# A change to a kernel

A Trainium2 kernel in raw Bass. Each change is traced through the code before it is run; then its result is given, and at the end why.

## The inputs

From the reference program:

~~~python
D_MODEL = 1024
BATCH = 1
SEQ = 256
DEPTH = 1
N_MEM = 256
SB_HEADS = 8
SB_HEAD_DIM = 64
SB_WIDTH = SB_HEADS * SB_HEAD_DIM
ML_HEADS = 4
ML_HEAD_DIM = 128
ML_WIDTH = ML_HEADS * ML_HEAD_DIM
ML_CONV = 4
ML_CHUNK = 128
XA_HEADS = 4
XA_HEAD_DIM = 128
XA_WIDTH = XA_HEADS * XA_HEAD_DIM
N_BRANCH = 3
D_FF = 2816
FF_CONV = 3
Q_BLOCK = 128
EPS = 1e-6
IN_SIZES = (SB_WIDTH, SB_WIDTH, SB_WIDTH, ML_WIDTH, ML_WIDTH, ML_WIDTH, ML_WIDTH,
            ML_HEADS, ML_HEADS, XA_WIDTH, N_BRANCH * D_MODEL)
IN_TOTAL = sum(IN_SIZES)
DEPTH_2 = 2
MEM_LEN = 256
HG_HEADS = 8
HG_KDIM = 128
HG_VDIM = 128
HG_QK_W = HG_HEADS * HG_KDIM
HG_WIDTH = HG_HEADS * HG_VDIM
HG_CHUNK = 64
MLA_HEADS = 8
MLA_NOPE = 64
MLA_ROPE = 32
MLA_VDIM = 64
MLA_WIDTH = MLA_HEADS * MLA_VDIM
MLA_Q_RANK = 256
MLA_KV_RANK = 128
ROPE_THETA = 10000.0
MEM_HEADS = 4
MEM_HDIM = 128
MEM_WIDTH = MEM_HEADS * MEM_HDIM
MIX_WIDTH = HG_WIDTH + MLA_WIDTH + MEM_WIDTH
IN_WIDTH = sum(IN_SIZES_2)
RMS_EPS = 1e-6
def setup_inputs(seed=0):
    out = dict(first_inputs(seed))
    for name, value in second_inputs(seed + 1).items():
        if name != "x":
            out[name + "_2"] = value
    return out
def setup_inputs(seed=0):
    import zlib
    import numpy as np
    out = dict(_drawn_inputs(seed))
    spreads = {}
    factors = {'g_mix': 3.499,
     'ml_conv_b': 8.0,
     'ml_b_i': 64.0,
     'ml_g_out': 8.0,
     'g_mem': 8.0,
     'xa_g_q': 8.0,
     'xa_g_k': 8.0,
     'g_ffn': 3.784,
     'ff_conv_b': 7.596,
     'mem_2': 6.149,
     'hgrn_lb_logits_2': 4.042,
     'hgrn_out_norm_2': 8.0,
     'mla_q_norm_2': 8.0,
     'mla_kv_norm_2': 8.0,
     'w_mla_uq_2': 4.52,
     'w_mla_uk_2': 5.019,
     'w_mla_uv_2': 2.892,
     'w_mem_k_2': 6.875,
     'w_mem_v_2': 5.94}
    for name, (base, spread) in spreads.items():
        noise = np.random.default_rng([zlib.crc32(name.encode()), seed]).standard_normal(out[name].shape)
        drawn = base * np.exp(spread * noise) if base else spread * noise
        out[name] = __import__('jax').numpy.asarray(drawn.astype(out[name].dtype))
    for name, factor in factors.items():
        out[name] = (out[name] * factor).astype(out[name].dtype)
    return out
~~~

## The kernel

This version passes the check below. Parts that the changes do not touch are left out, as marked.

~~~python
import contextlib
import math
import numpy as np
import concourse.bass as bass
from concourse import mybir
F32 = mybir.dt.float32
F32R = mybir.dt.float32r
U32 = mybir.dt.uint32
I32 = mybir.dt.int32
ALU = mybir.AluOpType
ACT = mybir.ActivationFunctionType
AX = mybir.AxisListType
P = 128
SEQ, DM = 256, 1024
NB = SEQ // P
KT = DM // P
EPS, LN_EPS, NEG = 1e-6, 1e-5, -1e30
LAYERS = 2
# ... lines 19 to 23 left out
FT = D_FF // P
# ... lines 25 to 29 left out
HALVES = (64, 32, 16, 8, 4, 2, 1)
SMALL = HALVES[2:]
def constants():
# ... lines 33 to 56 left out
    at, n = {}, 0
    for name, a in parts.items():
        at[name] = (n, n + a.shape[1])
# ... lines 60 to 75 left out
def piece_dims(loads):
    return loads[0][1], sum(n for _, _, n, _ in loads)
def wide(w, col, n=512, row=0, rows=DM):
    return [piece(w, r, 2, col, n) for r in range(row, row + rows, 2 * P)]
def block1_groups(a):
    w = a["w_in"][0]
    o = {}
    at = 0
# ... lines 84 to 105 left out
def layer_groups(a, L):
    w = a["w_in_2"][L]
    o = {}
    at = 0
# ... lines 110 to 130 left out
SLOTS = 4
class Signals:
    def __init__(self, new):
# ... lines 134 to 139 left out
        self.mem_in = new("mem_in")
        self.mem2_in = new("mem2_in")
        self.rows_in = new("rows_in")
        self.ln_in = new("ln_in")
        self.out_done = new("out_done")
# ... lines 145 to 147 left out
        self.mixed = new("mixed")
# ... lines 149 to 151 left out
        self.tree_ok = new("tree_ok")
        self.lb_a = new("lb_a")
# ... lines 154 to 159 stand in the diff
        self.tr_hi = new("tr_hi")
        self.xa_ss = new("xa_ss")
# ... lines 162 to 205 left out
        self.ff_l = new("ff_l")
# ... lines 207 to 245 left out
        self.ln_v = new("ln_v")
        self.ln_r = new("ln_r")
        self.eps_ok = new("eps_ok")
        self.merged = new("merged")
STAGES1, STAGES2 = 8, 6
# ... lines 251 to 254 left out
def stack_kernel(nc, a, out):
    groups = [((None, name), ps) for name, ps in block1_groups(a)]
    for L in range(LAYERS):
        groups += [((L, name), ps) for name, ps in layer_groups(a, L)]
    place, first, shape, pieces = {}, {}, {}, []
    for g, (key, ps) in enumerate(groups):
# ... lines 261 to 264 left out
    for c, loads in enumerate(pieces):
# ... lines 266 to 268 left out
    with ctx:
# ... lines 270 to 274 left out
        act_hi = sb("act_hi", [P, KT, SEQ], F32R)
        act_lo = sb("act_lo", [P, KT, SEQ], F32R)
        y_hi = sb("y_hi", [P, FT, SEQ], F32R)
        y_lo = sb("y_lo", [P, FT, SEQ], F32R)
        tree = sb("tree_r", [P, NB, 1 + len(HALVES), P], F32R)
        X = sb("X", [P, NB, DM])
        const = sb("const", [P, CONST.shape[1]])
        cols1 = sb("cols1", [P, 8, KT])
# ... lines 283 to 289 left out
        stat = sb("stat", [P, 256])
        epsb = sb("epsb", [P, 2])
        posi = sb("posi", [P, NB], I32)
        turns = sb("turns", [P, NB * ROPE // 2], I32)
        arena = sb("arena", [P, 16384])
# ... lines 295 to 312 left out
        def over(v, n):
            return v.unsqueeze(1).to_broadcast([v.shape[0], n, *v.shape[1:]])
# ... lines 315 to 321 left out
            def link(ins):
                count[0] += 1
                ins.then_inc(sem, 1)
                eng.wait_ge(sem, count[0])
            return link
        def done(name, L):
            return s.w_used, first[L, name] + len(shape[L, name])
        def out_of(name, L):
            g = place[L, name]
            return evac[g % 2], g // 2 + 1
        def bank(name, L=None):
            return proj[place[L, name] % 2][:, :, :]
        def tiles(name, L=None):
            return bank(name, L).rearrange("p b (j t) -> p (b j) t", t=SEQ)
        def stage(n, L):
            return s.mixed, n if L is None else STAGES1 + STAGES2 * L + n
        def pieces_until(name, L):
            return min(first[L, name] + len(shape[L, name]) + SLOTS, len(pieces))
        MEM = ar(4096, NB, DM)
        XN = ar(6144, NB, DM)
        QK, QKV = ar(0, 16, P), ar(2048, NB, 512)
# ... lines 343 to 370 left out
        LNG, LNB = ar(12288, DM), ar(13312, DM)
# ... lines 372 to 374 left out
        MEM_hi, MEM_lo = y_hi[:, 14:22, :], y_lo[:, 14:22, :]
        STG8, STG44, STG10, STG16 = arena[0:8, 0:1024], arena[0:44, 1024:1536], arena[0:10, 1536:1664], arena[0:16, 1664:1792]
        TREE_IN = ar(12288, 2048)
        def halves(mul, u, i):
            l = 4 * (u % 2) + i
            half = P if l == 0 else HALVES[l - 1]
            heads = slice(u // 2 * 2, u // 2 * 2 + 2)
            z, q, k = (x.rearrange("p h t -> p (h t)").rearrange("p (n s x) -> p n s x", s=2, x=half)
                       for x in (HZ[u % 2][:, i, :, :], HQT[:, heads, :], HKT[:, heads, :]))
            mul(z[:, :, 0, :], z[:, :, 0, :], k[:, :, 0, :], ALU.mult)
            return mul(z[:, :, 1, :], z[:, :, 1, :], q[:, :, 1, :], ALU.mult)
        block = ctx.enter_context(nc.Block())
# ... lines 387 to 403 stand in the diff
            pool.dma_start(gout[:, :], a["ml_g_out"].rearrange("l h d -> l (h d)").to_broadcast([P, 512])).then_inc(s.rows_in, 16)
# ... lines 405 to 409 left out
            for L in range(LAYERS):
                if L + 1 < LAYERS:
                    pool.wait_ge(*(stage(8, None) if L == 0 else stage(STAGES2, L - 1)))
# ... lines 413 to 421 left out
                pool.dma_start(LNG[:, :], a["ln_g_2"][L:L + 1, :].to_broadcast([P, DM])).then_inc(s.ln_in, 16)
                pool.dma_start(LNB[:, :], a["ln_b_2"][L:L + 1, :].to_broadcast([P, DM])).then_inc(s.ln_in, 16)
# ... lines 424 to 438 stand in the diff
                    if ready is not None:
                        ready(seen + k)
                    wh = whi[slot][:, 0:k * cols].rearrange("p (k c) -> p k c", c=cols)
                    wl = wlo[slot][:, 0:k * cols].rearrange("p (k c) -> p k c", c=cols)
                    last = None
                    if name.rstrip("0123456789") in FEATURE_MAJOR:
                        for j in range(cols // P):
                            o = o_feature[:, j, :]
                            for i in range(k):
                                begin, end = seen + i == 0, seen + i == total - 1
                                wc = slice(j * P, (j + 1) * P)
                                mm(o, wh[:, i, wc], hi[:, k0 + i, :], start=begin and j % 2 == 0, stop=False, skip_group_check=True)
                                mm(o, wh[:, i, wc], lo[:, k0 + i, :], start=False, stop=False, skip_group_check=True)
                                last = mm(o, wl[:, i, wc], hi[:, k0 + i, :], start=False, stop=end, skip_group_check=True)
                    else:
                        for b in range(NB):
                            o = o_token[:, b, 0:cols]
                            tb = slice(b * P, (b + 1) * P)
                            for i in range(k):
                                begin, end = seen + i == 0, seen + i == total - 1
# ... lines 459 to 464 stand in the diff
            def turn(n, src, tile0=0):
                for k in range(tile0, tile0 + n):
                    for b in range(NB):
                        last = nc.tensor.transpose(mix[:, k // 2, (k % 2) * SEQ + b * P:(k % 2) * SEQ + (b + 1) * P], src(k, b), ident)
                    if k % 2 or k == tile0 + n - 1:
                        last.then_inc(s.tr_done, 1)
# ... lines 471 to 500 left out
                nc.tensor.transpose(mix[:, 1, v * 44:(v + 1) * 44], STG44[:, v * P:(v + 1) * P], ident[0:44, 0:44])
# ... lines 502 to 512 stand in the diff
            project("xaq", None, act_hi, act_lo)
            project("sbq", None, act_hi, act_lo)
            pe.wait_ge(s.xa_n, 1)
            for j in range(8):
                for b in range(NB):
                    last = nc.tensor.transpose(mix[:, j // 2, (j % 2) * SEQ + b * P:(j % 2) * SEQ + (b + 1) * P], QK[:, (j // 4) * 8 + b * 4 + j % 4, :], ident)
# ... lines 519 to 526 left out
            pe.wait_ge(*out_of("sbv", None))
            for grp, more in enumerate((("mlq", "mlk"), ("mlv", "mlo"))):
                if grp:
                    pe.wait_ge(s.sb_yl, 1)
                else:
                    pe.wait_ge(*stage(4, None))
# ... lines 533 to 553 left out
            pe.wait_ge(*stage(5, None))
# ... lines 555 to 580 left out
            pe.wait_ge(*out_of("mlv", None))
# ... lines 582 to 592 left out
            pe.wait_ge(*stage(6, None))
# ... lines 594 to 599 left out
            for c in range(2):
                project(f"out1{c}", None, y_hi, y_lo, 8)
            pe.wait_ge(s.mem2_ok, 1)
            project("memk", None, MEM_hi, MEM_lo)
            pe.wait_ge(s.merged, 4)
            turn(KT, lambda k, b: MERGED[:, b, k * P:(k + 1) * P])
            pe.wait_ge(*stage(7, None))
# ... lines 607 to 631 stand in the diff
                pe.wait_ge(*out_of("memq", L))
                attend_scores(lambda h: MQT[:, h, :], lambda h: MKT[:, h, :])
                project("ckv", L, act_hi, act_lo)
                attend_turn(1 + L, MP)
                project("mlag", L, act_hi, act_lo)
                attend_values(1 + L, lambda m, h: MV[:, m, h * P:(h + 1) * P], MPT)
                pe.wait_ge(*stage(2, L))
# ... lines 639 to 643 left out
                pe.wait_ge(*stage(3, L))
# ... lines 645 to 703 left out
                def products(u):
# ... lines 705 to 709 left out
                    Z = HZ[u % 2]
                    for hd in range(2):
                        h = 2 * pair + hd
                        if four == 0:
                            z = Z[:, 0, hd, :]
                            last = mm(mix[:, 2, hd * P:(hd + 1) * P], z[:, 0:P], z[:, P:SEQ], start=True, stop=True)
                            for b in range(NB):
                                z = Z[:, 1, hd, b * P:(b + 1) * P]
                                at = SEQ + (2 * hd + b) * 64
                                mm(mix[0:64, 2, at:at + 64], z[:, 0:64], z[:, 64:P], start=True, stop=True)
                                z, at = Z[:, 2, hd, b * P:(b + 1) * P], (2 * hd + b) * 32
                                for n in range(2):
                                    mm(mix[64 * n:64 * n + 32, 3, at:at + 32], z[:, 64 * n:64 * n + 32], z[:, 64 * n + 32:64 * n + 64], start=True, stop=True)
                        for l in ((3,) if four == 0 else (4, 5, 6, 7, 8)):
                            zk, zq = (Z[:, l % 4, hd, :],) * 2 if l < 8 else (HKT[:, h, :], HQT[:, h, :])
                            at_bank, at = (3, P) if l == 3 else (2, (l - 4) * P) if l < 8 else (3, 0)
# ... lines 726 to 745 left out
                    pe.wait_ge(s.hg_sq, 4 * L + n + 1)
                    mm(mix[:, n, :], ones, HSQ[:, 2 * n:2 * n + 2, :], start=True, stop=True).then_inc(s.hg_ss, 1)
# ... lines 748 to 755 stand in the diff
                layer(L)
        @block.scalar
        def _(act):
            fn = nc.scalar.activation
            split = [0]
            def split_until(n):
                while split[0] < n:
                    c = split[0]
                    slot = c % SLOTS
                    act.wait_ge(w_loaded[slot], loaded[c])
                    if c >= SLOTS:
                        act.wait_ge(s.w_used, c - SLOTS + 1)
                    w = dims[c][0] * dims[c][1]
                    fn(whi[slot][:, 0:w], raw[slot][:, 0:w], ACT.Copy).then_inc(s.w_hi, 1)
                    split[0] += 1
            def leave(name, L, dst, func=ACT.Copy):
                split_until(pieces_until(name, L))
                act.wait_ge(*done(name, L))
                if name.rstrip("0123456789") in FEATURE_MAJOR:
                    src = tiles(name, L)
                else:
                    src = bank(name, L)[:, :, 0:piece_dims(shape[L, name][0])[1]]
                fn(dst, src, func).then_inc(out_of(name, L)[0], 1)
# ... lines 779 to 794 stand in the diff
            def attend_exp(i, PB, scale):
                for h in range(4):
                    act.wait_ge(s.at_m, 4 * i + h + 1)
                    for b in range(NB):
                        n = 2 * h + b
                        fn(PB[:, n, :], mix[:, h, b * SEQ:(b + 1) * SEQ], ACT.Exp, bias=stat[:, 80 + n:81 + n], scale=scale,
                           accum_out=stat[:, 88 + n:89 + n]).then_inc(s.at_e, 1)
            def attend_turned(i, PT):
                for h in range(4):
                    act.wait_ge(s.at_t, 4 * i + h + 1)
                    fn(PT[:, 2 * h:2 * h + 2, :], mix[:, h, :].rearrange("p (m t) -> p m t", m=2), ACT.Copy).then_inc(s.at_tk, 1)
            def attend_out(i, PB, y0, gated):
                for n in range(2):
                    if gated:
                        act.wait_ge(s.at_g, 2 * (i - 1) + n + 1)
                        src = PB[:, 2 * n:2 * n + 2, :]
                    else:
                        act.wait_ge(s.at_y, 2 * i + n + 1)
                        src = mix[:, n, :].rearrange("p (h t) -> p h t", h=2)
                    fn(y_hi[:, y0 + 2 * n:y0 + 2 * n + 2, :], src, ACT.Copy).then_inc(s.at_yh, 1)
            link = links(act, s.act_chain)
            act.dma_start(const[:, 0:P], a["const"][:, 0:P]).then_inc(s.ident_in, 16)
            for v, src in enumerate((a["g_mix"][0], a["g_mem"][0], a["g_ffn"][0])):
                act.dma_start(STG8[:, v * P:(v + 1) * P], src.rearrange("(j p) -> j p", p=P)).then_inc(s.params, 16)
# ... lines 819 to 825 left out
            act.dma_start(STG10[1:2, :], a["xa_g_k"]).then_inc(s.params, 16)
            act.dma_start(STG10[2:4, :], a["hgrn_out_norm_2"]).then_inc(s.params, 16)
# ... lines 828 to 848 stand in the diff
            LBX = stat[:, 96:112]
            link(fn(stat[:, 112:128], LBX, ACT.Abs))
            link(fn(stat[:, 112:128], stat[:, 112:128], ACT.Exp, scale=-1.0))
            fn(stat[:, 112:128], stat[:, 112:128], ACT.Ln, bias=1.0).then_inc(s.lb_b, 1)
# ... lines 853 to 856 left out
            rsqrt(stat[:, 16:32], stat[:, 0:16], XA_D, EPS, None).then_inc(s.xa_r, 1)
            leave("sbq", None, SBQK[:, 0:4, :])
            for j in range(8):
                if j % 2 == 0:
                    act.wait_ge(s.xa_t, j // 2 + 1)
                fn(QKT[:, j, :], mix[:, j // 2, (j % 2) * SEQ:(j % 2 + 1) * SEQ], ACT.Copy, scale=cols3[:, j // 4:j // 4 + 1]).then_inc(s.xa_tk, 1)
# ... lines 863 to 867 left out
            act.wait_ge(*stage(4, None))
            for grp in range(2):
# ... lines 870 to 873 left out
                fn(SBA, z, ACT.Abs, scale=SB_D ** -0.5).then_inc(s.sb_a, 1)
                act.wait_ge(s.sb_a, grp + 1)
                link(fn(SBA, SBA, ACT.Exp, scale=-1.0))
                fn(SBA, SBA, ACT.Ln, bias=1.0).then_inc(s.sb_l, 1)
# ... lines 878 to 882 left out
                fn(SBA, SBB, ACT.Exp, scale=SB_D ** -0.5).then_inc(s.sb_x, 1)
# ... lines 884 to 888 left out
                fn(y_hi[:, 4 + 2 * grp:6 + 2 * grp, :], mix[:, 0, :].rearrange("p (j t) -> p j t", t=SEQ), ACT.Copy).then_inc(s.sb_yh, 1)
            split_until(pieces_until("if", None))
            act.wait_ge(*out_of("if", None))
# ... lines 892 to 895 left out
            fn(l8, l8, ACT.Ln, bias=1.0).then_inc(s.ml_ln, 1)
            def gate(br, c, before=None):
                if before is not None:
                    act.wait_ge(*out_of(f"out{before}{c}", None))
# ... lines 900 to 902 left out
            fn(ROWS[3][0:4, :], ROWS[2][0:4, :], ACT.Exp, scale=-1.0).then_inc(s.ml_em, 1)
# ... lines 904 to 907 left out
            fn(MLD, MLD, ACT.Exp).then_inc(s.ml_de, 1)
# ... lines 909 to 911 left out
            rsqrt(stat[:, 56:64], stat[:, 48:56], ML_D, EPS, None).then_inc(s.ml_r, 1)
# ... lines 913 to 915 left out
            act.wait_ge(*stage(6, None))
# ... lines 917 to 923 left out
            act.wait_ge(*out_of("out11", None))
            leave("memk", None, MKT)
            turned("merged", None, KT, act_hi, lambda k: 1.0)
            for c in range(2):
# ... lines 928 to 934 stand in the diff
                act.wait_ge(*out_of(f"up{c}", None))
                fn(FU[c % 2][:, 2:4, :], FU[c % 2][:, 2:4, :], ACT.Silu).then_inc(s.ff_s, 1)
            def hidden_upper(c):
                act.wait_ge(s.ff_m, c + 1)
                fn(y_hi[:, 2 * c:2 * c + 2, :], FG[c % 2], ACT.Copy).then_inc(s.ff_h, 1)
            for c in range(FT // 2):
# ... lines 941 to 944 left out
                act.wait_ge(*done(name, None))
                if c >= 2:
                    act.wait_ge(s.ff_m, c - 1)
                for j in range(4):
                    t = 2 * c + j % 2 + FT * (j // 2)
                    last = fn(FU[c % 2][:, j, :], tiles(name)[:, j, :], ACT.Identity, scale=cols2[:, 2, t:t + 1], bias=cols2[:, 3, t:t + 1])
                last.then_inc(s.ff_c, 1)
                if c:
# ... lines 953 to 963 stand in the diff
                attend_exp(1 + L, MP, XA_D ** -0.5)
                leave("ckv", L, CK)
                attend_turned(1 + L, MPT)
                leave("mlag", L, LGT, ACT.Silu)
                attend_out(1 + L, MP, 0, True)
                act.wait_ge(*out_of("ckv", L))
# ... lines 970 to 976 left out
                fn(stat[:, 68:72], stat[:, 68:72], ACT.Exp, scale=-0.5).then_inc(s.ck_ss, 1)
# ... lines 978 to 984 left out
                act.wait_ge(*done("uk", L))
                for b in range(NB):
                    last = fn(LK[:, b, :, 0:NOPE], bank("uk", L)[:, b, :].rearrange("p (h d) -> p h d", h=MLA_H), ACT.Copy)
                last.then_inc(out_of("uk", L)[0], 1)
# ... lines 989 to 992 left out
                for n, dst in enumerate((LQT, LKT)):
                    for pr in range(4):
                        act.wait_ge(s.mla_t, 8 * L + 4 * n + pr + 1)
                        fn(dst[0:QK_D, 2 * pr:2 * pr + 2, :], mix[0:QK_D, pr, :].rearrange("p (h t) -> p h t", h=2), ACT.Copy).then_inc(s.mla_tk, 1)
                leave("hgf0", L, HF[:, 0:4, :])
                for grp in range(2):
# ... lines 999 to 1011 left out
                    fn(y_hi[:, 8 + 2 * grp:10 + 2 * grp, :], LY, ACT.Copy).then_inc(s.mla_yh, 1)
                    if grp == 0:
                        act.wait_ge(*out_of("hgf0", L))
                        act.wait_ge(*out_of("hgf1", L))
                        link(fn(HT, HF, ACT.Abs))
                        link(fn(HT, HT, ACT.Exp, scale=-1.0))
                        fn(HT, HT, ACT.Ln, bias=1.0).then_inc(s.hg_l, 1)
                act.wait_ge(*stage(4, L))
# ... lines 1020 to 1022 left out
                fn(HX, HX, ACT.Ln, bias=1.0).then_inc(s.hg_v, 1)
# ... lines 1024 to 1030 left out
                for n in range(4):
                    fn(LF_hi[:, n // 2, (n % 2) * 512:(n % 2 + 1) * 512], mix[:, n, :], ACT.Copy).then_inc(s.hg_lh, 1)
                for u in range(UNITS):
                    if u >= 2:
                        act.wait_ge(s.hg_pr, 8 * L + u - 1)
                    for i in range(4):
                        act.wait_ge(s.hg_d, 32 * L + 4 * u + i + 1)
                        fn(HZ[u % 2][:, :, i // 2, (i % 2) * P:(i % 2 + 1) * P], mix[:, i % 2, :].rearrange("p (l t) -> p l t", l=4), ACT.Exp).then_inc(s.hg_e, 1)
                leave("hgg1", L, HGT[:, 4:8, :], ACT.Silu)
                act.wait_ge(s.hg_at, L + 1)
                for n in range(4):
# ... lines 1042 to 1044 left out
                    fn(HSQ[:, 2 * n:2 * n + 2, :], o, ACT.Square).then_inc(s.hg_sq, 1)
# ... lines 1046 to 1049 left out
                for n in range(4):
                    r = HR[:, 2 * n:2 * n + 2, :]
                    fn(r, r, ACT.Exp, scale=-0.5).then_inc(s.hg_r, 1)
                for n in range(4):
                    act.wait_ge(s.hg_y, 4 * L + n + 1)
# ... lines 1055 to 1063 stand in the diff
                layer(L)
        @block.vector
        def _(dve):
            tt, ts, stt = nc.vector.tensor_tensor, nc.vector.tensor_scalar, nc.vector.scalar_tensor_tensor
            copy = nc.vector.tensor_copy
            split = [0]
            def split_until(n):
                while split[0] < n:
                    c = split[0]
                    slot = c % SLOTS
                    w = dims[c][0] * dims[c][1]
                    dve.wait_ge(s.w_hi, c + 1)
                    tt(wlo[slot][:, 0:w], raw[slot][:, 0:w], f32(whi[slot][:, 0:w]), ALU.subtract).then_inc(s.w_lo, 1)
                    split[0] += 1
            def norm(i, src):
                dve.wait_ge(s.norm_r, i + 1)
# ... lines 1080 to 1097 stand in the diff
                    dve.wait_ge(s.at_s, 4 * i + h + 1)
                    m = stat[:, 80 + 2 * h:82 + 2 * h]
                    link(nc.vector.tensor_reduce(m, mix[:, h, :].rearrange("p (b m) -> p b m", b=2), AX.X, ALU.max, negate=True))
                    ts(m, m, scale, None, ALU.mult).then_inc(s.at_m, 1)
# ... lines 1102 to 1106 left out
            def attend_out(i, PB, y0, gate):
                for n in range(2):
                    hs = slice(2 * n, 2 * n + 2)
                    src = mix[:, n, :].rearrange("p (h t) -> p h t", h=2)
                    if gate is not None:
                        dve.wait_ge(s.at_y, 2 * i + n + 1)
                        tt(PB[:, hs, :], src, gate[:, hs, :], ALU.mult).then_inc(s.at_g, 1)
                        src = PB[:, hs, :]
# ... lines 1115 to 1118 left out
            def add_to_x(name, L):
                split_until(pieces_until(name, L))
                dve.wait_ge(*done(name, L))
                c = int(name[-1])
                x = X[:, :, c * 512:(c + 1) * 512]
                tt(x, bank(name, L), x, ALU.add).then_inc(out_of(name, L)[0], 1)
            link = links(dve, s.dve_chain)
            nc.vector.memset(epsb[:, 0:1], EPS)
            nc.vector.memset(epsb[:, 1:2], LN_EPS).then_inc(s.eps_ok, 1)
            dve.wait_ge(s.par_t, 1)
            copy(cols1[:, :, :].rearrange("p v k -> p (v k)"), mix[:, 0, 0:64])
            copy(cols2[:, :, :].rearrange("p v k -> p (v k)"), mix[:, 1, 0:176])
# ... lines 1131 to 1142 stand in the diff
            dve.wait_ge(s.consts, 16)
            LBX, LBL = stat[:, 96:112], stat[:, 112:128]
            tt(LBX[:, 0:8], lb[:, 0, :], lb[:, 1, :], ALU.subtract)
            tt(LBX[:, 8:16], lb[:, 1, :], lb[:, 0, :], ALU.subtract).then_inc(s.lb_a, 1)
# ... lines 1147 to 1171 left out
            ts(cos, cos, PI, -PI, ALU.min, ALU.max).then_inc(s.trig_in, 1)
# ... lines 1173 to 1175 left out
            for name in ("xak", "xaq"):
                dve.wait_ge(*out_of(name, None))
            link(tt(QK_SQ, QK, QK, ALU.mult))
            nc.vector.tensor_reduce(stat[:, 0:16], QK_SQ, AX.X, ALU.add).then_inc(s.xa_ss, 1)
            dve.wait_ge(s.xa_r, 1)
            tt(QK, QK, spread(stat[:, 16:32], P), ALU.mult).then_inc(s.xa_n, 1)
# ... lines 1182 to 1185 left out
            attend_out(0, XP, 0, None).then_inc(s.mixed, 1)
# ... lines 1187 to 1235 left out
            src, dst = 0, 1
            for n in range(8):
# ... lines 1238 to 1240 left out
                src, dst = dst, src
# ... lines 1242 to 1254 left out
            def branch(br, c):
                name, cols = f"out{br}{c}", slice(c * 512, (c + 1) * 512)
                split_until(pieces_until(name, None))
                dve.wait_ge(*out_of(f"gate{br}{c}", None))
                dve.wait_ge(*done(name, None))
                to = GTMP if br else MERGED[:, :, cols]
                tt(to, bank(name), GATE[:, :, cols], ALU.mult).then_inc(out_of(name, None)[0], 1)
                if br:
                    dve.wait_ge(*out_of(name, None))
                    tt(MERGED[:, :, cols], MERGED[:, :, cols], GTMP, ALU.add).then_inc(s.merged, 1)
# ... lines 1265 to 1269 left out
            tt(MLW, MLW, over(cst("causal"), 4), ALU.mult).then_inc(s.ml_w, 1)
# ... lines 1271 to 1281 left out
            nc.vector.tensor_reduce(stat[:, 48:56], MLSQ, AX.X, ALU.add).then_inc(s.ml_ss, 1)
# ... lines 1283 to 1288 left out
            turned("ml", None, 4, y_hi[:, 8:12, :], y_lo[:, 8:12, :], None).then_inc(s.mixed, 1)
            split_until(pieces_until("gate21", None))
            turned("mem2", None, KT, MEM_hi, MEM_lo, None).then_inc(s.mem2_ok, 1)
# ... lines 1292 to 1296 left out
                branch(1, c)
            split_until(pieces_until("memk", None))
# ... lines 1299 to 1305 stand in the diff
                dve.wait_ge(s.ff_s, c + 1)
                if c >= 2:
                    dve.wait_ge(s.ff_h, c - 1)
                tt(FG[c % 2], FU[c % 2][:, 0:2, :], FU[c % 2][:, 2:4, :], ALU.mult).then_inc(s.ff_m, 1)
            def hidden_lower(c):
                dve.wait_ge(s.ff_h, c + 1)
                y = slice(2 * c, 2 * c + 2)
                tt(y_lo[:, y, :], FG[c % 2], f32(y_hi[:, y, :]), ALU.subtract).then_inc(s.ff_l, 1)
            for c in range(FT // 2):
# ... lines 1315 to 1319 left out
                for d in (1, 2):
                    for j in range(4):
                        t = 2 * c + j % 2 + FT * (j // 2)
                        u = FU[c % 2][:, j, d:SEQ]
                        last = stt(u, tiles(name)[:, j, 0:SEQ - d], cols2[:, 2 - d, t:t + 1], u, ALU.mult, ALU.add)
                    if d == 1:
                        link(last)
                last.then_inc(out_of(name, None)[0], 1)
                if c:
# ... lines 1329 to 1338 stand in the diff
                for name in ("memq", "memg"):
                    split_until(pieces_until(name, L))
# ... lines 1341 to 1343 left out
                dve.wait_ge(*out_of("memg", L))
                attend_out(1 + L, MP, 0, MGT).then_inc(s.mixed, 1)
# ... lines 1346 to 1353 left out
                turned("c", L, 3, C_hi, C_lo, lambda k: cur[:, 1 + k:2 + k]).then_inc(s.mixed, 1)
                for name in ("hgq0", "uqa", "uqb", "uk", "uv"):
                    split_until(pieces_until(name, L))
                for name in ("uqa", "uqb", "uk"):
                    dve.wait_ge(*out_of(name, L))
# ... lines 1359 to 1468 left out
                for n in range(4):
                    o, hs = HO[:, 2 * n:2 * n + 2, :], slice(2 * n, 2 * n + 2)
                    dve.wait_ge(s.hg_r, 4 * L + n + 1)
                    link(stt(o, o, cur[:, 0:1], HR[:, hs, :], ALU.mult, ALU.mult))
                    tt(o, o, HGT[:, hs, :], ALU.mult).then_inc(s.hg_y, 1)
                for n in range(4):
                    hs = slice(2 * n, 2 * n + 2)
# ... lines 1476 to 1504 stand in the diff
                layer(L)
_INS = ["x", "mem", "g_mix", "w_in", "ml_conv_w", "ml_conv_b", "ml_b_i", "ml_b_f", "ml_g_out", "g_mem", "w_mem_kv",
# ... lines 1507 to 1522 left out
~~~

## The check

Each version is built for the chip and then run in the instruction-level simulator with its race detector on. The run must end, and the outputs must be finite and agree with the reference within bounds. A version can fail by a data race, a semaphore race, a deadlock, NaN or inf, wrong values, a read of memory that it has not written, or a refusal by the build. The simulator fills memory that was never written with NaN and refuses most reads of bytes that still belong to an earlier tile.

## Change 1, to the kernel above

~~~diff
--- before.py
+++ after.py
@@ -154,6 +154,11 @@
         self.lb_b = new("lb_b")
         self.trig_in = new("trig_in")
         self.trig_a = new("trig_a")
+        self.mem_r = new("mem_r")
+        self.mem_lo = new("mem_lo")
+        self.x_lo = new("x_lo")
+        self.tok_half = new("tok_half")
+        self.ln_x = new("ln_x")
         self.norm_r = new("norm_r")
         self.norm_x = new("norm_x")
         self.tr_done = new("tr_done")
@@ -387,17 +392,23 @@
         @block.sync
         def _(sp):
             for c, loads in enumerate(pieces):
+                if c == 1:
+                    for b in range(NB):
+                        sp.dma_start(MEM[:, b, :], a["mem"][0, b * P:(b + 1) * P]).then_inc(s.mem_in, 16)
                 if c >= SLOTS:
                     sp.wait_ge(s.w_lo, c - SLOTS + 1)
                 k, n = dims[c]
                 view = raw[c % SLOTS][:, 0:k * n].rearrange("p (k c) -> p k c", c=n)
                 for src, _, cols, shift in loads:
                     sp.dma_start(view[:, :, shift:shift + cols], src).then_inc(w_loaded[c % SLOTS], 16)
+            sp.wait_ge(s.ln_x, LAYERS)
+            sp.dma_start(out[0, 0:P], X[:, 0, :]).then_inc(s.out_done, 16)
             sp.wait_ge(*stage(STAGES2, LAYERS - 1))
-            sp.dma_start(out[0].rearrange("(b p) d -> p b d", p=P), X[:, :, :]).then_inc(s.out_done, 16)
-            sp.wait_ge(s.out_done, 16)
+            sp.dma_start(out[0, P:SEQ], X[:, 1, :]).then_inc(s.out_done, 16)
+            sp.wait_ge(s.out_done, 32)
         @block.gpsimd
         def _(pool):
+            pool.wait_ge(s.mem_in, 32)
             pool.dma_start(TREE_IN[:, :], a["tree"]).then_inc(s.tree_in, 16)
             pool.dma_start(rowbias[:, 0:4], a["ml_b_i"].to_broadcast([P, 4])).then_inc(s.rows_in, 16)
             pool.dma_start(rowbias[:, 4:8], a["ml_b_f"].to_broadcast([P, 4])).then_inc(s.rows_in, 16)
@@ -424,15 +435,17 @@
         @block.tensor
         def _(pe):
             mm = nc.tensor.matmul
-            def project(name, L, hi, lo, tile0=0, ready=None):
+            def project(name, L, hi, lo, tile0=0, ready=None, part=None, half=None):
                 g, ps, c0 = place[L, name], shape[L, name], first[L, name]
-                if g >= 2:
+                begin_at, end_at = part or (0, len(ps))
+                if g >= 2 and begin_at == 0:
                     pe.wait_ge(evac[g % 2], g // 2)
                 o_feature, o_token = tiles(name, L), bank(name, L)
-                k0 = tile0
                 total = sum(piece_dims(loads)[0] for loads in ps)
-                seen = 0
-                for n, loads in enumerate(ps):
+                seen = sum(piece_dims(loads)[0] for loads in ps[:begin_at])
+                k0 = tile0 + seen
+                for n in range(begin_at, end_at):
+                    loads = ps[n]
                     slot = (c0 + n) % SLOTS
                     pe.wait_ge(s.w_lo, c0 + n + 1)
                     k, cols = piece_dims(loads)
@@ -459,6 +472,8 @@
                                 mm(o, hi[:, k0 + i, tb], wh[:, i, :], start=begin, stop=False)
                                 mm(o, hi[:, k0 + i, tb], wl[:, i, :], start=False, stop=False)
                                 last = mm(o, lo[:, k0 + i, tb], wh[:, i, :], start=False, stop=end)
+                            if half is not None and n == len(ps) - 1 and b == 0:
+                                last.then_inc(half, 1)
                     last.then_inc(s.w_used, 1)
                     k0 += k
                     seen += k
@@ -502,11 +517,11 @@
             nc.tensor.transpose(mix[:, 2, 0:10], STG10, ident[0:10, 0:10])
             nc.tensor.transpose(mix[:, 2, 16:32], STG16, ident[0:16, 0:16]).then_inc(s.par_t, 1)
             pe.wait_ge(*stage(1, None))
+            pe.wait_ge(s.mem_in, 32)
+            turn(KT, lambda k, b: MEM[:, b, k * P:(k + 1) * P])
+            project("xak", None, MEM_hi, MEM_lo, ready=lambda k: pe.wait_ge(s.mem_lo, k))
+            pe.wait_ge(*stage(2, None))
             pe.wait_ge(s.norm_x, 1)
-            turn(KT, lambda k, b: XN[:, b, k * P:(k + 1) * P])
-            pe.wait_ge(*stage(2, None))
-            project("xak", None, MEM_hi, MEM_lo)
-            pe.wait_ge(s.norm_x, 2)
             turn(KT, lambda k, b: XN[:, b, k * P:(k + 1) * P])
             project("xav", None, MEM_hi, MEM_lo)
             pe.wait_ge(*stage(3, None))
@@ -607,25 +622,31 @@
             for c in range(2):
                 project(f"o{c}", None, act_hi, act_lo)
             project("memv", None, MEM_hi, MEM_lo)
-            pe.wait_ge(s.norm_x, 3)
+            pe.wait_ge(s.norm_x, 2)
             turn(KT, lambda k, b: XN[:, b, k * P:(k + 1) * P])
             pe.wait_ge(*stage(8, None))
             for c in range(FT // 2):
                 project(f"up{c}", None, act_hi, act_lo)
-            for c in range(2):
-                project(f"down{c}", None, y_hi, y_lo, ready=lambda k: pe.wait_ge(s.ff_l, (k + 1) // 2))
+            project("down0", None, y_hi, y_lo, ready=lambda k: pe.wait_ge(s.ff_l, (k + 1) // 2))
+            project("down1", None, y_hi, y_lo, part=(0, 5))
             def layer(L):
                 before = None if L == 0 else L - 1
-                for half in range(2):
-                    if L == 0:
-                        pe.wait_ge(*out_of(f"down{half}", None))
-                    elif half == 0:
-                        pe.wait_ge(*stage(STAGES2, L - 1))
-                    turn(KT // 2, lambda k, b: X[:, b, k * P:(k + 1) * P], half * KT // 2)
-                if L:
+                def x_ready(k):
+                    pe.wait_ge(s.x_lo, 8 * L + k)
+                if L == 0:
+                    pe.wait_ge(*out_of("down0", None))
+                    turn(KT // 2, lambda k, b: X[:, b, k * P:(k + 1) * P], 0)
+                    project("down1", None, y_hi, y_lo, part=(5, 11), half=s.tok_half)
+                    project("memq", L, act_hi, act_lo, ready=x_ready, part=(0, 2))
+                    pe.wait_ge(*out_of("down1", None))
+                    turn(KT // 2, lambda k, b: X[:, b, k * P:(k + 1) * P], KT // 2)
+                    project("memq", L, act_hi, act_lo, ready=x_ready, part=(2, 4))
+                else:
+                    pe.wait_ge(*stage(STAGES2, L - 1))
+                    turn(KT, lambda k, b: X[:, b, k * P:(k + 1) * P])
                     project("memv", L - 1, MEM_hi, MEM_lo)
+                    project("memq", L, act_hi, act_lo, ready=x_ready)
                 pe.wait_ge(*stage(1, L))
-                project("memq", L, act_hi, act_lo)
                 project("memg", L, act_hi, act_lo)
                 for name in ("memk", "memv"):
                     pe.wait_ge(*out_of(name, before))
@@ -748,8 +769,8 @@
                 for c in range(2):
                     project(f"mlaout{c}", L, y_hi, y_lo, 8)
                 pe.wait_ge(*stage(5, L))
-                for c in range(2):
-                    project(f"hgout{c}", L, y_hi, y_lo)
+                project("hgout0", L, y_hi, y_lo)
+                project("hgout1", L, y_hi, y_lo, half=s.tok_half)
                 if L + 1 < LAYERS:
                     project("memk", L, MEM_hi, MEM_lo)
             for L in range(LAYERS):
@@ -779,16 +800,16 @@
             def rsqrt(dst, src, n, eps, count):
                 link(fn(dst, src, ACT.Ln, bias=epsb[:, 0:1] if eps == EPS else epsb[:, 1:2], scale=1.0 / n))
                 return fn(dst, dst, ACT.Exp, scale=-0.5)
-            def norm(i, src):
+            def norm(src):
                 for b in range(NB):
                     last = fn(XN[:, b, :], src[:, b, :], ACT.Square, accum_out=stat[:, 64 + b:65 + b])
                 link(last)
                 rsqrt(stat[:, 66:68], stat[:, 64:66], DM, EPS, None).then_inc(s.norm_r, 1)
-            def turned(what, L, n, dst, scale):
+            def turned(what, L, n, dst, scale, at=0):
                 banks, _ = TURN1[what] if L is None else TURN2[what]
                 if L is not None:
                     banks += TURN1["end"][0] + TURN2["end"][0] * L
-                for k in range(n):
+                for k in range(at, at + n):
                     if k % 2 == 0:
                         act.wait_ge(s.tr_done, banks + k // 2 + 1)
                     fn(dst[:, k, :], mix[:, k // 2, (k % 2) * SEQ:(k % 2 + 1) * SEQ], ACT.Copy, scale=scale(k)).then_inc(s.tr_hi, 1)
@@ -828,21 +849,30 @@
             act.dma_start(STG10[4:8, :], a["mla_q_norm_2"].rearrange("l (j p) -> (l j) p", p=P)).then_inc(s.params, 16)
             act.dma_start(STG10[8:10, :], a["mla_kv_norm_2"]).then_inc(s.params, 16)
             act.dma_start(STG16[:, :], a["hgrn_lb_logits_2"].rearrange("l (j p) -> (l j) p", p=P)).then_inc(s.params, 16)
-            act.dma_start(MEM[:, :, :], a["mem"][0].rearrange("(b p) d -> p b d", p=P)).then_inc(s.mem_in, 16)
             act.dma_start(X[:, :, :], a["x"][0].rearrange("(b p) d -> p b d", p=P)).then_inc(s.x_in, 16)
             act.dma_start(const[:, P:], a["const"][:, P:]).then_inc(s.consts, 16)
             act.wait_ge(s.eps_ok, 1)
-            act.wait_ge(s.mem_in, 16)
-            norm(0, MEM)
-            split_until(SLOTS)
+            split_until(1)
             act.wait_ge(*stage(1, None))
             turned("mem", None, KT, MEM_hi, lambda k: cols1[:, 1, k:k + 1])
+            split_until(SLOTS)
             act.wait_ge(s.x_in, 16)
-            act.wait_ge(*stage(2, None))
-            norm(1, X)
-            leave("xak", None, QK[:, 8:16, :].rearrange("p (b h) d -> p b (h d)", b=NB))
+            norm(X)
+            MEM_SS, MEM_R = stat[:, 232:234], stat[:, 234:236]
+            for b in range(NB):
+                last = fn(XN[:, b, :], MEM[:, b, :], ACT.Square, accum_out=MEM_SS[:, b:b + 1])
+            link(last)
+            rsqrt(MEM_R, MEM_SS, DM, EPS, None).then_inc(s.mem_r, 1)
+            def leave_mem(name, dst):
+                split_until(pieces_until(name, None))
+                act.wait_ge(s.mem_r, 1)
+                act.wait_ge(*done(name, None))
+                for b in range(NB):
+                    last = fn(dst[:, b, :], bank(name)[:, b, :], ACT.Copy, scale=MEM_R[:, b:b + 1])
+                last.then_inc(out_of(name, None)[0], 1)
+            leave_mem("xak", QK[:, 8:16, :].rearrange("p (b h) d -> p b (h d)", b=NB))
             turned("h", None, KT, act_hi, lambda k: cols1[:, 0, k:k + 1])
-            leave("xav", None, QKV)
+            leave_mem("xav", QKV)
             act.wait_ge(s.tree_in, 16)
             fn(tree[:, :, :, :].rearrange("p b l t -> p (b l t)"), TREE_IN, ACT.Copy).then_inc(s.tree_ok, 1)
             act.wait_ge(s.lb_a, 1)
@@ -928,7 +958,7 @@
                 split_until(pieces_until(f"o{c}", None))
             for c in range(2):
                 act.wait_ge(*out_of(f"o{c}", None))
-            norm(2, X)
+            norm(X)
             leave("memv", None, MV)
             turned("ffn", None, KT, act_hi, lambda k: cols1[:, 2, k:k + 1])
             def hidden_gate(c):
@@ -953,11 +983,15 @@
                     hidden_upper(c - 1)
             hidden_gate(FT // 2 - 1)
             hidden_upper(FT // 2 - 1)
-            for c in range(2):
-                split_until(pieces_until(f"down{c}", None))
+            split_until(pieces_until("down0", None))
             def layer(L):
-                turned("x", L, KT, act_hi, lambda k: 1.0)
-                if L:
+                if L == 0:
+                    split_until(first[None, "down1"] + 5 + SLOTS)
+                    turned("x", L, KT // 2, act_hi, lambda k: 1.0)
+                    split_until(first[L, "memq"] + 2)
+                    turned("x", L, KT // 2, act_hi, lambda k: 1.0, KT // 2)
+                else:
+                    turned("x", L, KT, act_hi, lambda k: 1.0)
                     leave("memv", L - 1, MV)
                 leave("memq", L, MQT)
                 leave("memg", L, MGT, ACT.Silu)
@@ -1055,9 +1089,9 @@
                     fn(y_hi[:, 2 * n:2 * n + 2, :], HO[:, 2 * n:2 * n + 2, :], ACT.Copy).then_inc(s.hg_yh, 1)
                 for name in ("mlaout0", "mlaout1", "hgout0", "hgout1"):
                     split_until(pieces_until(name, L))
+                nc.scalar.preload_act_table(ACT.Sqrt)
                 act.wait_ge(s.ln_v, L + 1)
-                link(fn(stat[:, 76:78], stat[:, 72:76].rearrange("p (b m) -> p b m", m=2)[:, :, 1], ACT.Ln, bias=epsb[:, 1:2]))
-                fn(stat[:, 76:78], stat[:, 76:78], ACT.Exp, scale=-0.5).then_inc(s.ln_r, 1)
+                fn(stat[:, 76:78], stat[:, 72:76].rearrange("p (b m) -> p b m", m=2)[:, :, 1], ACT.Sqrt, bias=epsb[:, 1:2]).then_inc(s.ln_r, 1)
                 if L + 1 < LAYERS:
                     leave("memk", L, MKT)
             for L in range(LAYERS):
@@ -1080,18 +1114,20 @@
                 for b in range(NB):
                     last = ts(XN[:, b, :], src[:, b, :], stat[:, 66 + b:67 + b], None, ALU.mult)
                 last.then_inc(s.norm_x, 1)
-            def turned(what, L, n, hi, lo, scale):
+            def turned(what, L, n, hi, lo, scale, at=0, each=None):
                 _, ntiles = TURN1[what] if L is None else TURN2[what]
                 if L is not None:
                     ntiles += TURN1["end"][1] + TURN2["end"][1] * L
-                for k in range(n):
+                for k in range(at, at + n):
                     if k % 2 == 0:
-                        dve.wait_ge(s.tr_hi, ntiles + min(k + 2, n))
+                        dve.wait_ge(s.tr_hi, ntiles + min(k + 2, at + n))
                     src = mix[:, k // 2, (k % 2) * SEQ:(k % 2 + 1) * SEQ]
                     if scale is None:
                         last = tt(lo[:, k, :], src, f32(hi[:, k, :]), ALU.subtract)
                     else:
                         last = stt(lo[:, k, :], src, scale(k), f32(hi[:, k, :]), ALU.mult, ALU.subtract)
+                    if each is not None:
+                        last.then_inc(each, 1)
                 return last
             def attend_shares(i, PB, scale):
                 for h in range(4):
@@ -1131,12 +1167,13 @@
             copy(cols3[:, :], mix[:, 2, 0:10])
             copy(lb[:, 0:2, :].rearrange("p v k -> p (v k)"), mix[:, 2, 16:32]).then_inc(s.mixed, 1)
             dve.wait_ge(*stage(1, None))
-            dve.wait_ge(s.mem_in, 16)
-            norm(0, MEM)
+            split_until(1)
+            turned("mem", None, KT, MEM_hi, MEM_lo, lambda k: cols1[:, 1, k:k + 1], each=s.mem_lo)
+            dve.wait_ge(s.mem_lo, KT)
+            nc.vector.memset(stat[:, 236:237], 0.0).then_inc(s.mixed, 1)
             split_until(SLOTS)
-            turned("mem", None, KT, MEM_hi, MEM_lo, lambda k: cols1[:, 1, k:k + 1]).then_inc(s.mixed, 1)
             dve.wait_ge(s.x_in, 16)
-            norm(1, X)
+            norm(0, X)
             split_until(pieces_until("xak", None))
             turned("h", None, KT, act_hi, act_lo, lambda k: cols1[:, 0, k:k + 1]).then_inc(s.mixed, 1)
             split_until(pieces_until("xav", None))
@@ -1299,7 +1336,7 @@
             turned("merged", None, KT, act_hi, act_lo, None).then_inc(s.mixed, 1)
             for c in range(2):
                 add_to_x(f"o{c}", None)
-            norm(2, X)
+            norm(1, X)
             split_until(pieces_until("memv", None))
             turned("ffn", None, KT, act_hi, act_lo, lambda k: cols1[:, 2, k:k + 1]).then_inc(s.mixed, 1)
             def hidden(c):
@@ -1329,10 +1366,24 @@
                     hidden_lower(c - 1)
             hidden(FT // 2 - 1)
             hidden_lower(FT // 2 - 1)
-            for c in range(2):
-                add_to_x(f"down{c}", None)
+            add_to_x("down0", None)
             def layer(L):
-                link(turned("x", L, KT, act_hi, act_lo, None))
+                if L == 0:
+                    split_until(first[None, "down1"] + 5 + SLOTS)
+                    turned("x", L, KT // 2, act_hi, act_lo, None, each=s.x_lo)
+                    split_until(first[L, "memq"] + 2)
+                    for b in range(NB):
+                        if b:
+                            dve.wait_ge(*done("down1", None))
+                        else:
+                            dve.wait_ge(s.tok_half, 1)
+                        x = X[:, b, 512:1024]
+                        last = tt(x, bank("down1")[:, b, :], x, ALU.add)
+                    last.then_inc(out_of("down1", None)[0], 1)
+                    turned("x", L, KT // 2, act_hi, act_lo, None, KT // 2, s.x_lo)
+                else:
+                    turned("x", L, KT, act_hi, act_lo, None, each=s.x_lo)
+                dve.wait_ge(s.x_lo, 8 * L + 8)
                 ts(X[:, :, :], X[:, :, :], ALPHA, None, ALU.mult).then_inc(s.mixed, 1)
                 if L:
                     split_until(pieces_until("memv", L - 1))
@@ -1476,29 +1527,39 @@
                     dve.wait_ge(s.hg_yh, 4 * L + n + 1)
                     last = tt(y_lo[:, hs, :], HO[:, hs, :], f32(y_hi[:, hs, :]), ALU.subtract)
                 last.then_inc(s.mixed, 1)
-                for name in ("mlaout0", "mlaout1", "hgout0", "hgout1"):
+                for name in ("mlaout0", "mlaout1", "hgout0"):
                     add_to_x(name, L)
-                for c in range(2):
-                    dve.wait_ge(*out_of(f"hgout{c}", L))
                 st = stat[:, 128:152].rearrange("p (b c s) -> p b c s", b=NB, c=2)
+                dve.wait_ge(*out_of("hgout0", L))
                 for b in range(NB):
-                    for c in range(2):
-                        last = nc.vector.bn_stats(st[:, b, c, :], X[:, b, c * 512:(c + 1) * 512])
-                link(last)
-                for b in range(NB):
-                    last = nc.vector.bn_aggr(stat[:, 72 + 2 * b:74 + 2 * b], st[:, b, :, :])
-                last.then_inc(s.ln_v, 1)
-                dve.wait_ge(s.ln_r, L + 1)
-                for b in range(NB):
-                    last = ts(X[:, b, :], X[:, b, :], stat[:, 72 + 2 * b:73 + 2 * b], stat[:, 76 + b:77 + b], ALU.subtract, ALU.mult)
-                link(last)
-                dve.wait_ge(s.ln_in, 32 * L + 32)
-                link(tt(X[:, :, :], X[:, :, :], over(LNG, NB), ALU.mult))
+                    nc.vector.bn_stats(st[:, b, 0, :], X[:, b, 0:512])
                 copy(cur[:, 0:1], cols3[:, 3:4])
                 copy(cur[:, 1:3], cols3[:, 6:8])
                 copy(cur[:, 3:4], cols3[:, 9:10])
                 copy(cur[:, 4:20], lb[:, 2:4, :].rearrange("p v k -> p (v k)"))
-                tt(X[:, :, :], X[:, :, :], over(LNB, NB), ALU.add).then_inc(s.mixed, 1)
+                split_until(pieces_until("hgout1", L))
+                for b in range(NB):
+                    if b:
+                        dve.wait_ge(*done("hgout1", L))
+                    else:
+                        dve.wait_ge(s.tok_half, L + 2)
+                    x = X[:, b, 512:1024]
+                    last = tt(x, bank("hgout1", L)[:, b, :], x, ALU.add)
+                    if b:
+                        last.then_inc(out_of("hgout1", L)[0], 1)
+                        dve.wait_ge(*out_of("hgout1", L))
+                    else:
+                        link(last)
+                    link(nc.vector.bn_stats(st[:, b, 1, :], x))
+                    last = nc.vector.bn_aggr(stat[:, 72 + 2 * b:74 + 2 * b], st[:, b, :, :])
+                last.then_inc(s.ln_v, 1)
+                dve.wait_ge(s.ln_r, L + 1)
+                link(nc.vector.reciprocal(stat[:, 76:78], stat[:, 76:78]))
+                dve.wait_ge(s.ln_in, 32 * L + 32)
+                for b in range(NB):
+                    x = X[:, b, :]
+                    link(stt(x, x, stat[:, 72 + 2 * b:73 + 2 * b], LNG, ALU.subtract, ALU.mult))
+                    stt(x, x, stat[:, 76 + b:77 + b], LNB, ALU.mult, ALU.add).then_inc(s.mixed if b else s.ln_x, 1)
                 if L + 1 < LAYERS:
                     split_until(pieces_until("memk", L))
             for L in range(LAYERS):
~~~

### Trace

1. The diff, hunk by hunk:
- Signals: adds mem_r, mem_lo, x_lo, tok_half, ln_x.
- sync: two half loads of MEM after piece 0 (mem_in to 32); output stored in two halves. gpsimd waits mem_in 32.
- project: `part` and `half` arguments.
- tensor opening: transposes raw MEM instead of XN, and xak waits on mem_lo.
- tensor middle: norm_x 3 becomes 2; down1 is split 5 + 6 pieces, and memq is interleaved in layer 0.
- tensor tail: hgout1 signals tok_half.
- scalar `norm` loses its index; `turned` gains `at`.
- scalar opening: norm(X), then Square of MEM into XN with sums in stat[232:234], rsqrt in 234:236, and leave_mem scaling.
- scalar layer 0: split counts. Scalar tail: Sqrt.
- vector: `turned` gains `at` and `each`; the opening drops norm(MEM) and adds a memset of stat column 236; down1 is added per token half; the layer-norm tail is rewritten.

2. MEM loads. Each of the two DMAs adds 16 and every consumer waits for 32, so partial counts cannot satisfy a wait. The Trainium skill's DMA page says that only the full increment means that data has landed; 32 is both full increments. PE waits `s.mem_in, 32` before transposing. ACT does not wait mem_in itself, yet its first MEM read follows turned("mem"), which waits tr_done, signalled by PE transposes issued after that wait. Closed.

3. Opening order on PE, ACT and DVE. Does xak deadlock? PE turns MEM and signals tr_done 1 to 4. ACT runs split_until(1), stage 1, then turned: tr_hi 1 to 8. DVE runs split_until(1), then turned with mem_lo 1 to 8. After that, both split through SLOTS = 4. xak has four pieces of two tiles, so ready waits mem_lo 2, 4, 6, 8 and w_lo 1 to 4. All arrive with no return dependency. The memset supplies the second `mixed` increment that turned("mem") used to give, so stage 2 keeps its value. No hang.

4. XN in the opening. DVE and ACT both write it. The ACT sequence now is:
`norm(X)`: for b = 0, 1, Square writes XN[:, b, :]; link; `rsqrt(...).then_inc(s.norm_r, 1)`.
Next come `MEM_SS, MEM_R = ...` and `last = fn(XN[:, b, :], MEM[:, b, :], ACT.Square, accum_out=MEM_SS[:, b:b + 1])` for b = 0, 1.
DVE: `dve.wait_ge(s.norm_r, i + 1)` with i = 0, so norm_r 1; then `ts(XN[:, b, :], src[:, b, :], stat[:, 66 + b:67 + b], ...)` for b = 0, 1, and norm_x becomes 1. PE waits norm_x 1 and transposes XN into mix.

5. Question: what keeps ACT's MEM Squares away from DVE's normalised X? Between the norm_r increment and the first MEM Square, ACT has no wait. The earlier version had `act.wait_ge(*stage(2, None))` between its two norms, and the first XN was fully transposed and consumed by then; that wait is gone. The first ACT waits after the MEM Squares are the link on its own chain and later ones inside leave_mem, all too late. DVE waits only norm_r, which is signalled before the MEM Squares. No line of the hunk, which is printed whole there, orders them.

6. Are the bytes really the same? `XN = ar(6144, NB, DM)` covers arena columns 6144 to 8191 for both, and both write [:, b, :] for b = 0 and 1. ACT at b = 0 begins right after the norm_r increment, just when DVE's wait on norm_r 1 is met. These are a write against a write from two engines; PE's transposes after norm_x 1 also read XN with nothing ordering them against ACT's second Square pass. The architecture page of the Trainium skill states that engines run in parallel and synchronise only through semaphores. The pair is therefore an unordered access on every schedule.

7. leave_mem itself. MEM_R is written on ACT, followed by a wait on mem_r 1 on the same engine, then read as scale per token block, dst[:, b, :] being [P, 512] of QK or QKV. stat 232:236 lies inside 256, and column 236 is a separate byte range. No further fault.

8. down1 split. It has 11 pieces (22 tiles). PE uses 0 to 4, so w_used reaches first + 5. ACT's split_until(first + 9) needs at most first + 5: met. After the half turn, pieces 5 to 8 need w_lo up to first + 9, and split_until(memq first + 2) needs w_used first + 9: met, taking memq as the next group. `start` uses seen + i == 0, so part (5, 11), with seen 10, continues the accumulation. k0 = tile0 + seen matches. memq's ready counts are x_lo 2, 4, then 6, 8, and 8L + k in layer 1. The second part skips the evac wait because begin_at is 2. Closed.

9. tok_half. It is raised after b = 0 of the last piece: down1 gives 1, hgout1 in layers 0 and 1 gives 2 and 3. DVE waits 1 and L + 2. Block b = 0 is a 512-column bank, and PE then writes only b = 1's bank, so no bank is shared between reader and writer.

10. Layer-norm tail. ACT Sqrt waits ln_v L + 1 and signals ln_r; DVE waits ln_r, then links reciprocal. The stt for b = 0 signals ln_x; sync waits ln_x 2 and stores X[:, 0, :] while DVE works on block 1. Block 1 has the stage wait. out_done totals 32. The printed lines do not show the definition of preload_act_table; nothing printed makes it illegal.

11. Weighing. Counts, splits and halves hold. The certain fault is step 5: ACT's MEM Square into XN has no order against DVE's norm(0, X) writes and PE's reads, on the first pass of the kernel. Wrong values could follow, but the detector should meet the unordered writes first. The forecast is a data race on XN.

Verdict before the run: it fails with a data race (chance of passing: 4 in 100).

### Result

The version failed with a data race.

~~~text
RaceCondition: Single-core race (core 0)
WRITE(arena) without proper synchronization with prior op WRITE(arena) which is Activation instruction #33, but this WRITE is only synchronized with Activation instructions through #32.
Prior Instruction I-8422 : ACT Activation out=[dt.float32@arena_set+6144:[[16384, 128], [1, 1024]], dt.float32@stat_set+232:[[256, 128], [1, 1]]] in=[dt.float32@arena_set+4096:[[16384, 128], [1, 1024]], 0, 1, 0] func=ActivationFunctionType.Square 
Current Instruction I-10203 : DVE TensorScalarPtr wait:S[norm_r]>=1 out=[dt.float32@arena_set+6144:[[16384, 128], [1, 1024]]] in=[dt.float32@X_set:[[2048, 128], [1, 1024]], dt.float32@stat_set+66:[[256, 128], [1, 1]]] op0=AluOpType.mult reverse0=False op1=AluOpType.bypass reverse1=False apply_transpose=False is_tensor_scalar_addr=False is_scalar_tensor_tensor=False is_tensor_tensor_scan=False negate_second_output=False 
~~~

## Trying a fix

Step 5 found this fault: prior I-8422 is ACT's MEM Square into arena 6144 with sums at stat 232, and current I-10203 is DVE's norm multiply released by norm_r 1. Running the MEM Squares before `norm(X)` puts them behind that signal, without another wait.

~~~diff
--- before.py
+++ after.py
@@ -858,5 +858,4 @@
             split_until(SLOTS)
             act.wait_ge(s.x_in, 16)
-            norm(X)
             MEM_SS, MEM_R = stat[:, 232:234], stat[:, 234:236]
             for b in range(NB):
@@ -864,4 +863,5 @@
             link(last)
             rsqrt(MEM_R, MEM_SS, DM, EPS, None).then_inc(s.mem_r, 1)
+            norm(X)
             def leave_mem(name, dst):
                 split_until(pieces_until(name, None))
~~~

Both MEM Squares now finish at a link before the X Squares reuse XN, and norm_r comes after all four. DVE and PE therefore follow every ACT write there. MEM_R has its own columns and mem_r still guards it; no count changes and no cyclic wait arises. The remaining risk is a later fault in the down1 split or the layer-norm tail, or a left-out user of stat 232 to 236. Chance of passing: 82 in 100.

The patched version passed the check.

The run confirms that the reordered opening passes the check; the patched version was not run on a chip. The patch cures the fault with no new wait. "behind that signal" is loose: the MEM Squares now stand ahead of norm_r. "every ACT write there" holds for the opening only, since a later `norm(X)` writes XN again. Given up: the overlap of the MEM Squares with DVE's `norm(0, X)`. They still wait for x_in, though they read only MEM.

## Why change 1 failed

The rule, from the architecture page of the Trainium skill and the message together: engines run in parallel, and an increment covers only what precedes it. In the kernel before the change, `act.wait_ge(*stage(2, None))` separated the two norms.

A chip could be harmed too: squares of MEM could replace normalised X before PE transposes it (not run).

The trace in hindsight. The forecast was right. Step 5 decided it by finding no ACT wait between the norm_r increment and the first MEM Square; step 6 matched the bytes, arena columns 6144 to 8191, and the message names the first 1024 of them. Recounted: mem_in 2 × 16 = 32; down1 `seen` 5 × 2 = 10; tok_half 1, 2, 3; out_done 32.

The result names only the write against the write; the PE read that step 6 adds is not named. Step 10 left the definition of `preload_act_table` open; the patched version keeps that call, so the check accepts it. The counts closed in steps 2, 3, 8 and 9 also stand unchanged in the patched version.

To carry over. When a scratch buffer gets a second use on the producing engine, check that every write to it precedes the increment that its other-engine user waits for, or waits for that user to finish. Look especially where a removed stage wait stood between the two uses.
